# A change to a kernel

A Trainium2 kernel in raw Bass. Each change is traced through the code before it is run; then its result is given, and at the end why.

## The inputs

From the reference program:

~~~python
D_MODEL = 1024
BATCH = 1
SEQ = 256
DEPTH = 1
HEAD_DIM = 64
MIX_WIDTH = D_MODEL
A_WIDTH = D_MODEL // 4
A_HEADS = A_WIDTH // HEAD_DIM
A_DK = HEAD_DIM
A_DV = HEAD_DIM
B_WIDTH = D_MODEL // 2
B_BLOCKS = B_WIDTH // HEAD_DIM
B_CONV = 4
LRU_C = 8.0
C_WIDTH = MIX_WIDTH - A_WIDTH - B_WIDTH
C_HEADS = C_WIDTH // HEAD_DIM
C_DV = HEAD_DIM
C_DK = C_DV // 2
C_GATE_RANK = 16
C_GATE_NORM = 16.0
CHUNK = 64
D_FF = 2688
FFN_CONV = 3
EPS = 1e-6
F_FLOOR = 1e-20
IN_SIZES = (A_HEADS * A_DK, A_HEADS * A_DK, A_HEADS * A_DV, A_HEADS * A_DV,
            B_WIDTH, B_WIDTH,
            C_HEADS * C_DK, C_HEADS * C_DK, C_WIDTH, C_WIDTH, C_GATE_RANK)
IN_SPLITS = tuple(int(s) for s in np.cumsum(IN_SIZES)[:-1])
IN_COLS = int(sum(IN_SIZES))
DEPTH_2 = 2
BLK = 128
GRID_W = 64
WIN_HEADS = 4
WIN_KV_HEADS = 2
WINDOW = 128
MLA_HEADS = 4
MLA_Q_RANK = 256
MLA_KV_RANK = 128
MLA_NOPE = 64
MLA_ROPE = 32
MLA_V = 64
AX_HEADS = 4
AX_KV_HEADS = 2
DIFF_HEADS = 4
DIFF_QK = 32
def setup_inputs(seed=0):
    out = dict(first_inputs(seed))
    for name, value in second_inputs(seed + 1).items():
        if name != "x":
            out[name + "_2"] = value
    return out
def setup_inputs(seed=0):
    import zlib
    import numpy as np
    out = dict(_drawn_inputs(seed))
    spreads = {}
    factors = {'hgrn_norm': 3.765,
     'rg_b_a': 8.0,
     'rg_b_x': 4.866,
     'gla_b_gate': 4.128,
     'gla_norm': 3.719,
     'win_sink_2': 8.0,
     'mla_q_norm_2': 8.0,
     'mla_kv_norm_2': 8.0,
     'ax_q_norm_2': 8.0,
     'ax_k_norm_2': 8.0,
     'diff_subln_2': 8.0}
    for name, (base, spread) in spreads.items():
        noise = np.random.default_rng([zlib.crc32(name.encode()), seed]).standard_normal(out[name].shape)
        drawn = base * np.exp(spread * noise) if base else spread * noise
        out[name] = jnp.asarray(drawn.astype(out[name].dtype))
    for name, factor in factors.items():
        out[name] = (out[name] * factor).astype(out[name].dtype)
    return out
~~~

## The kernel

This version passes the check below. Parts that the changes do not touch are left out, as marked.

~~~python
from contextlib import ExitStack
import numpy as np
import concourse.bass as bass
from concourse import mybir
from concourse.alu_op_type import AluOpType as ALU
F32 = mybir.dt.float32
BF16 = mybir.dt.bfloat16
I32 = mybir.dt.int32
F32R = mybir.dt.float32r
ACT = mybir.ActivationFunctionType
X = mybir.AxisListType.X
P = 128
S = 256
M = S // P
D = 1024
KD = D // P
HALF = 512
HD = 64
# ... lines 19 to 35 left out
MLA_Q, MLA_KV, MLA_KR = 512, 768, 896
AX_Q, AX_V = 928, 1312
DF_Q, DF_K, DF_V = 1440, 1696, 1952
NOPE, ROPE = 64, 32
DFF2 = 2816
FT2 = DFF2 // P
EPS2 = 1e-5
ALPHA = float((2 * LAYERS) ** 0.25)
WCOLS = 256
def constants():
# ... lines 46 to 51 left out
    win = np.where(dist <= 128, -slopes[:4, None, None] * dist, np.float32(-1e30)).astype(np.float32)
    dif = (-slopes[4:, None, None] * dist).astype(np.float32)
# ... lines 54 to 60 left out
    cm, sm = angles(pos, ROPE)
# ... lines 62 to 85 left out
def program(nc, A, C, out):
    ctx = ExitStack()
    with ctx:
# ... lines 89 to 91 left out
        bank = [ctx.enter_context(nc.psum_tensor(f"bank{i}", [P, HALF], F32)) for i in range(8)]
# ... lines 93 to 96 left out
        c_pe, c_act, c_dve, c_pool = (counter(n) for n in ("pe_steps", "act_steps", "dve_steps", "pool_steps"))
# ... lines 98 to 113 left out
        def need(eng, *marks):
            best = {}
            for c, v in marks:
                best[id(c)] = (c, max(v, best.get(id(c), (c, 0))[1]))
            for c, v in best.values():
                if v > 0:
                    eng.wait_ge(c.sem, v)
        def did(eng, ins):
            return {id(pe): c_pe, id(act): c_act, id(dve): c_dve, id(pool): c_pool}[id(eng)].tick(ins)
# ... lines 123 to 140 left out
        proj = sb("proj", [P, M, IN2])
        act32 = sb("act32", [P, 2, S])
        actTh = sb("actTh", [P, 2, S], F32R)
        actTl = sb("actTl", [P, 2, S], F32R)
        nonlin = sb("nonlin", [P, 2, S])
        conv = sb("conv", [P, 2, S])
        ident = sb("ident", [P, P])
# ... lines 148 to 154 left out
        stats = sb("stats", [P, M, 2, 6])
        mv = sb("mv", [P, M, 2])
        ms = sb("ms", [P, M])
        sd = sb("sd", [P, M])
        rs = sb("rs", [P, M])
        nmr = sb("nmr", [P, M])
        gbo = sb("gbo", [P, M, D])
        big = sb("big", [P, 12900])
# ... lines 163 to 177 left out
        def bc(ap, axis, count):
            shape = list(ap.shape)
            shape.insert(axis, count)
            return ap.unsqueeze(axis).to_broadcast(shape)
        def all_partitions(ap1d, width):
            return ap1d.rearrange("(a n) -> a n", a=1).to_broadcast([P, width])
        ring_state = {"next": 0, "staged_free": [[], []], "split_free": [[], []], "dn_staged_free": [[], []], "dn_split_free": [[], []]}
# ... lines 185 to 188 left out
        def prepare(dram, width=WCOLS):
            i = ring_state["next"]
            ring_state["next"] = 1 - i
            need(sp, *ring_state["staged_free"][i])
            v = st_gu[i][:, :].rearrange("p (k n) -> p k n", k=KD)
            ld = c_gu[i].tick(sp.dma_start(v[:, :, 0:width], dram.rearrange("(k p) n -> p k n", p=P)), 16)
            hv = hi_gu[i][:, :].rearrange("p (k n) -> p k n", k=KD)
            lv = lo_gu[i][:, :].rearrange("p (k n) -> p k n", k=KD)
            need(act, ld, *ring_state["split_free"][i])
            h = c_gu_hi[i].tick(act.activation(hv[:, :, 0:width], v[:, :, 0:width], ACT.Copy))
            need(dve, h)
# ... lines 200 to 235 stand in the diff
                ps, hi, lo = bank[b][:, 0:S], xTh[:, k, :], xTl[:, k, :]
                if bias:
                    full = act32[:, k % 2, :]
                    e = (dve, act)[k % 2]
                    need(e, t, *tmp_free[k % 2])
                    if e is dve:
                        f = did(dve, dve.tensor_scalar(full, ps, gain(k), bias(k), ALU.mult, ALU.add))
                    else:
                        f = did(act, act.activation(full, ps, ACT.Identity, scale=gain(k), bias=bias(k)))
                    freed[k % 2] = [f]
                    need(act, f)
                    h = did(act, act.activation(hi, full, ACT.Copy))
                    need(dve, h, f)
                    d = did(dve, dve.tensor_tensor(lo, full, hi.bitcast(F32), ALU.subtract))
                    tmp_free[k % 2] = (d,)
                else:
                    need(act, t)
                    h = did(act, act.activation(hi, ps, ACT.Copy, scale=gain(k)) if gain else act.activation(hi, ps, ACT.Copy))
                    need(dve, h)
                    if gain:
                        d = dve.scalar_tensor_tensor(out=lo, in0=ps, scalar=gain(k), in1=hi.bitcast(F32), op0=ALU.mult, op1=ALU.subtract)
                    else:
                        d = dve.tensor_tensor(lo, ps, hi.bitcast(F32), ALU.subtract)
                    d = did(dve, d)
                    freed[k % 2] = [d]
# ... lines 261 to 288 stand in the diff
                for m in range(M):
                    k = did(pool, pool.tensor_tensor(x[:, m, :], n[:, m, :], gb[:, 0, :], ALU.mult))
                    if bias:
                        need(pool, k)
                        k = did(pool, pool.tensor_tensor(x[:, m, :], x[:, m, :], gb[:, 1, :], ALU.add))
                done = [*done, k]
            return done
        def token_chunk(prepared, out_of, ready):
            slot, split, width, hv, lv = prepared
            need(pe, split, *ready)
            for m in range(M):
                ms_ = slice(m * P, (m + 1) * P)
# ... lines 301 to 303 left out
            ring_state["split_free"][slot] = [t]
# ... lines 305 to 329 left out
        def ffn(gate_w, up_w, down_w, tiles, ready, convolved):
# ... lines 331 to 339 left out
            def split_next(it, t, which):
                if which == "gu":
                    act.wait_ge(c_gu[t].sem, at(c_gu[t], it * 32 + 32))
                    act.wait_ge(c_up.sem, at(c_up, it * 2 + t + 1))
                    act.activation(hi_gu[t][:, :], st_gu[t][:, :], ACT.Copy).then_inc(c_gu_hi[t].sem, 1)
                    dve.wait_ge(c_gu_hi[t].sem, at(c_gu_hi[t], it + 1))
                    dve.tensor_tensor(lo_gu[t][:, :], st_gu[t][:, :], hi_gu[t][:, :].bitcast(F32), ALU.subtract).then_inc(c_gu_lo[t].sem, 1)
                else:
                    act.wait_ge(c_dn[t].sem, at(c_dn[t], it * 16 + 16))
                    act.wait_ge(c_down.sem, at(c_down, it * 2 + t + 1))
                    act.activation(hi_dn[t][:, :], st_dn[t][:, :], ACT.Copy).then_inc(c_dn_hi[t].sem, 1)
                    dve.wait_ge(c_dn_hi[t].sem, at(c_dn_hi[t], it + 1))
                    dve.tensor_tensor(lo_dn[t][:, :], st_dn[t][:, :], hi_dn[t][:, :].bitcast(F32), ALU.subtract).then_inc(c_dn_lo[t].sem, 1)
            def turn(it, here, ahead):
# ... lines 354 to 360 left out
                for t in range(here):
# ... lines 362 to 369 left out
                    if convolved:
                        tap_at = (lambda tap: parc[:, tap, bass.ds(it * 2 + t, 1)])
                        act.activation(conv[:, t, :], g[:, 0:S], ACT.Identity, scale=tap_at(2), bias=tap_at(3)).then_inc(c_conv.sem, 1)
                        for tap in (1, 0):
# ... lines 374 to 376 left out
                            dve.scalar_tensor_tensor(out=cs, in0=g[:, 0:S - lag], scalar=tap_at(tap), in1=cs,
                                                     op0=ALU.mult, op1=ALU.add).then_inc(c_conv.sem, 1)
                        act.wait_ge(c_conv.sem, at(c_conv, (it * 2 + t) * 3 + 3))
                        act.activation(nonlin[:, t, :], conv[:, t, :], ACT.Gelu_apprx_tanh).then_inc(c_gelu.sem, 1)
                    else:
                        act.activation(nonlin[:, t, :], g[:, 0:S], ACT.Silu).then_inc(c_gelu.sem, 1)
                    dve.wait_ge(c_gelu.sem, at(c_gelu, it * 2 + t + 1))
                    dve.wait_ge(c_up.sem, at(c_up, it * 2 + t + 1))
                    dve.scalar_tensor_tensor(out=act32[:, t, :], in0=nonlin[:, t, :], scalar=1.0 if convolved else 0.5,
                                             in1=u[:, 0:S], op0=ALU.mult, op1=ALU.mult).then_inc(c_prod.sem, 1)
                    act.wait_ge(c_prod.sem, at(c_prod, it * 2 + t + 1))
                    act.activation(actTh[:, t, :], act32[:, t, :], ACT.Copy).then_inc(c_ahi.sem, 1)
                    dve.wait_ge(c_ahi.sem, at(c_ahi, it * 2 + t + 1))
                    dve.tensor_tensor(actTl[:, t, :], act32[:, t, :], actTh[:, t, :].bitcast(F32), ALU.subtract).then_inc(c_alo.sem, 1)
                    if t < ahead:
                        split_next(it, t, "gu")
                for t in range(here):
                    pe.wait_ge(c_alo.sem, at(c_alo, it * 2 + t + 1))
                    pe.wait_ge(c_dn_lo[t].sem, at(c_dn_lo[t], it))
                    for m in range(M):
                        for h in range(2):
                            hs = slice(h * HALF, (h + 1) * HALF)
                            ts = slice(m * P, (m + 1) * P)
                            i = mm3(bank[2 * m + h][:, :], (actTh[:, t, ts], actTl[:, t, ts]), (hi_dn[t][:, hs], lo_dn[t][:, hs]),
                                    False, False, skip_group_check=True)
# ... lines 402 to 407 stand in the diff
            if tiles % 2:
                turn(tiles // 2, 1, 0)
            for t in range(2):
                uses = (tiles + 1 - t) // 2 - 1
                for cs, per in ((c_gu, 32), (c_dn, 16), (c_gu_hi, 1), (c_dn_hi, 1), (c_gu_lo, 1), (c_dn_lo, 1)):
                    cs[t].n += per * uses
            for c, per in ((c_gate, 1), (c_up, 1), (c_down, 1), (c_gelu, 1), (c_prod, 1), (c_ahi, 1), (c_alo, 1), (c_conv, 3 if convolved else 0)):
# ... lines 415 to 418 left out
            ring_state.update(next=0, staged_free=[[(c_gu_lo[i], c_gu_lo[i].n)] for i in range(2)], split_free=[[t], [t]],
                              dn_staged_free=[[(c_dn_lo[i], c_dn_lo[i].n)] for i in range(2)], dn_split_free=[[t], [t]])
            return [t]
        def layer(l):
            at = 0
            gv = {}
            for name, width in (("mla_q_norm_2", 256), ("mla_kv_norm_2", 128), ("ax_q_norm_2", 64), ("ax_k_norm_2", 64),
                                ("diff_subln_2", 64), ("win_sink_2", 4)):
                gv[name] = gains[:, at:at + width]
                c_gain2.tick(act.dma_start(gv[name], all_partitions(A[name][l], width)), 16)
# ... lines 429 to 433 left out
            gains_in = c_gain2.tick(act.dma_start(gv["init"], all_partitions(C["lam_init"][l], 2)), 16)
# ... lines 435 to 439 left out
            ln_ok = did(dve, dve.tensor_copy(lnT[:, :, :].rearrange("p a b -> p (a b)"), bank[4][:, 0:48]))
# ... lines 441 to 457 left out
            done = norm(summed, ALPHA, EPS2, True, lambda k: lnT[:, 0, k:k + 1], lambda k: lnT[:, 3, k:k + 1], token_gain=gb_in)
            pool_done = done[-1:]
            freed = [list(done), list(done)]
            chunk_ok = []
            for ci, c0 in enumerate(starts):
# ... lines 463 to 468 left out
                k2_ = did(act, act.activation(proj[:, 1, c0:c0 + width], bank[b0 + 1][:, 0:width], ACT.Copy))
                freed[ci % 2] = [k1, k2_]
                chunk_ok += [k1, k2_]
                if ci + 2 < len(starts):
                    prepared.append(w_in_chunk(ci + 2))
            W2o = A["w_out_2"][l]
            out_ahead = [prepare(W2o[:, c * WCOLS:(c + 1) * WCOLS]) for c in range(2)]
            wuq3 = st_dn[0][:, 0:768].rearrange("p (k n) -> p k n", k=2)
            wukv2 = st_dn[1][:, 0:HALF]
            need(sp, *ring_state["dn_staged_free"][0], *ring_state["dn_staged_free"][1])
            uq_in = c_uq.tick(sp.dma_start(wuq3, A["mla_w_uq_2"][l].rearrange("(k p) n -> p k n", p=P)), 16)
            ukv_in = c_uq.tick(sp.dma_start(wukv2, A["mla_w_ukv_2"][l]), 16)
            gb_in = ln_rows(1, pool_done)
            need(dve, gains_in)
            lp = gv["lam"].rearrange("p (a b) -> p a b", a=4)
            lsum, lexp, lam = small[:, 0, 0:2], small[:, 1, 0:2], small[:, 2, 0:1]
            k = did(dve, dve.tensor_tensor(sq2[:, 0:64].rearrange("p (a b) -> p a b", a=2), lp[:, 0:4:2, :], lp[:, 1:4:2, :], ALU.mult))
            need(dve, k)
            k = did(dve, dve.tensor_reduce(lsum, sq2[:, 0:64].rearrange("p (a b) -> p a b", a=2), X, ALU.add))
            need(act, k)
            k = did(act, act.activation(lexp, lsum, ACT.Exp))
            need(dve, k)
            k = did(dve, dve.tensor_tensor(lam, lexp[:, 0:1], lexp[:, 1:2], ALU.subtract))
            need(dve, k)
# ... lines 493 to 579 stand in the diff
                if kind == "win":
                    return ([(lambda m, h=h: proj[:, m, WIN_Q + h * HD:WIN_Q + (h + 1) * HD]) for h in range(4)],
                            [(lambda m, h=h: proj[:, m, WIN_K + h * HD:WIN_K + (h + 1) * HD]) for h in range(2)], HD)
                if kind == "mla":
                    return ([(lambda m, h=h: mq[:, m, h, :]) for h in range(4)], [(lambda m, h=h: mkk[:, m, h, :]) for h in range(4)], 96)
                if kind == "ax":
                    return ([(lambda m, h=h: proj[:, m, AX_Q + h * HD:AX_Q + (h + 1) * HD]) for h in range(4)],
# ... lines 587 to 613 stand in the diff
            out_col = {"win": 0, "mla": 256, "ax": 512, "dif": 768}
            cat = proj
            v_of = {"win": (proj, WIN_V), "mla": (n, 768), "ax": (proj, AX_V), "dif": (proj, DF_V)}
            om = [gbo[:, m, :] for m in range(M)]
            st = {}
# ... lines 619 to 626 stand in the diff
                q_, k_ = sets[si]
                i2 = u % 2
                need(pe, ready_t[kind], *bank_s[i2])
                for z in range(2):
                    if kind == "dif":
                        r0, qh, kh, dim = 32 * z, pr, pr, 32
                    else:
                        r0, qh, dim = 0, 2 * pr + z, (96 if kind == "mla" else HD)
                        kh = qh if kind == "mla" else pr
                    i = pe.matmul(bank[i2][:, z * S:(z + 1) * S], q_[r0:r0 + dim, qh, m * P:(m + 1) * P], k_[r0:r0 + dim, kh, :],
                                  start=True, stop=True)
                    if kind == "dif" and z == 0:
                        need(pe, did(pe, i))
                t = did(pe, i)
                if u + 1 == len(units) or units[u + 1][0] != kind:
                    set_reads[si] = (t,)
                s3 = bank[i2][:, :].rearrange("p (a b) -> p a b", a=2)
                p3 = pb[:, i2, :].rearrange("p (a b) -> p a b", a=2)
                nm, sm, rr = small[:, 4 + i2, 0:2], small[:, 6 + i2, 0:2], small[:, 8 + i2, 0:2]
                scale = {"win": 1.0, "dif": 1.0, "ax": SCALE_C, "mla": SCALE_B}[kind]
                need(dve, t, *pb_read[i2])
                if kind in ("win", "dif"):
                    bias = win_bias[:, m, 2 * pr:2 * pr + 2, :] if kind == "win" else bc(dif_bias[:, m, pr, :], 1, 2)
                    k = did(dve, dve.scalar_tensor_tensor(out=p3, in0=s3, scalar=SCALE_A if kind == "win" else SCALE_D, in1=bias,
                                                          op0=ALU.mult, op1=ALU.add))
                    bank_s[i2] = (k,)
                    src = p3
# ... lines 654 to 656 left out
                k = did(dve, dve.tensor_reduce(nm, src, X, ALU.max, negate=True))
                need(dve, k)
                if kind == "win":
                    k = did(dve, dve.tensor_tensor(nm, nm, nsink[:, 2 * pr:2 * pr + 2], ALU.min))
# ... lines 661 to 693 stand in the diff
                t = did(pe, i)
                pb_read[i2] = (t,)
                need(act, t, *ptb_read[i2])
# ... lines 697 to 710 stand in the diff
                    for kt in range(M):
                        i = pe.matmul(bank[b][:, z * HD:(z + 1) * HD], ptb[:, i2, (2 * z + kt) * P:(2 * z + kt + 1) * P],
                                      vb[:, kt, v0 + vh * HD:v0 + (vh + 1) * HD], start=(kt == 0), stop=(kt == 1))
                t = did(pe, i)
                ptb_read[i2] = (t,)
                need(dve, t)
                if kind == "dif":
                    o0 = out_col[kind] + pr * HD
                    k = did(dve, dve.tensor_copy(om[m][:, o0:o0 + HD], bank[b][:, 0:HD]))
# ... lines 720 to 725 stand in the diff
                return k
# ... lines 727 to 741 stand in the diff
                need(dve, (c_dve, c_dve.n))
                k = did(dve, dve.tensor_tensor(sq2[:, 0:256], d3, d3, ALU.mult))
                need(dve, k)
                k = did(dve, dve.tensor_reduce(hq[:, m, 0:4], sq2[:, 0:256].rearrange("p (h d) -> p h d", d=HD), X, ALU.add))
            need(dve, k)
            k = did(dve, dve.tensor_scalar(hq[:, :, 0:4], hq[:, :, 0:4], 1.0 / HD, EPS2, ALU.mult, ALU.add))
            need(act, k)
            k = did(act, act.activation(hq[:, :, 0:4], hq[:, :, 0:4], ACT.Sqrt))
            need(dve, k)
            k = did(dve, dve.reciprocal(hq[:, :, 0:4], hq[:, :, 0:4]))
            need(dve, k)
            k = did(dve, dve.tensor_scalar(hq[:, :, 0:4], hq[:, :, 0:4], gv["init"][:, 1:2], None, ALU.mult))
            need(dve, k)
            for m in range(M):
                d3 = om[m][:, 768:1024].rearrange("p (h d) -> p h d", d=HD)
# ... lines 757 to 763 stand in the diff
            summed = ffn(*swiglu_weights(1), FT2, done, False)
            gb_in = ln_rows(2, done[-1:])
            norm(summed, ALPHA, EPS2, True, lambda k: lnT[:, 2, k:k + 1], lambda k: lnT[:, 5, k:k + 1], token_gain=gb_in)
        def scatter_rows(dst_rows, at, dram1d, count):
            c_row.tick(pool.dma_start(dst_rows[at:at + count, :], dram1d.rearrange("(a n) -> a n", n=P)), 16)
        ident_in = c_ident.tick(sp.dma_start(ident[:, :], C["ident"]), 16)
# ... lines 770 to 772 left out
        ig = proj[:, :, 0:D]
# ... lines 774 to 784 left out
        gain_bc = proj[:, 0, 1552:2064].rearrange("p (a b) -> p a b", a=2)
# ... lines 786 to 875 left out
        def copy_by(eng, dst, scale=None):
# ... lines 877 to 1002 left out
        for lev in range(len(LEVELS) + 1):
# ... lines 1004 to 1027 left out
            for kt, qt, dst in pairs:
# ... lines 1029 to 1039 left out
                for b in range(4):
                    w = len(BANK_HEADS[b])
                    o = scoreT[dst][:, BANK_SLOT[b]:BANK_SLOT[b] + w, :]
                    p3 = bank[bs[b]][:, 0:w * P].rearrange("p (a b) -> p a b", a=w)
# ... lines 1044 to 1065 left out
        sq = dd[:, 0:512]
# ... lines 1067 to 1093 left out
        for j, dst in enumerate((0, 1, 6, 7)):
            b = 4 + j
            for m in range(M):
                i = pe.transpose(bank[b][:, m * P:(m + 1) * P], o_tok[:, m, j * P:(j + 1) * P], ident[:, :])
            t = did(pe, i)
            need(act, t)
            k = did(act, act.activation(xTh[:, dst, :], bank[b][:, 0:S], ACT.Copy))
            need(dve, k)
            k = did(dve, dve.tensor_tensor(xTl[:, dst, :], bank[b][:, 0:S], xTh[:, dst, :].bitcast(F32), ALU.subtract))
# ... lines 1103 to 1108 left out
        hT_ok = norm(summed, 1.0, EPS1, False, lambda k: col("norm_ffn", k), None)
        summed = ffn(*geglu, FT1, hT_ok, True)
        norm(summed, 1.0, EPS1, False, lambda k: col("norm_final", k), None, token_gain=g_in)
        c2 = Carve()
        win_bias, dif_bias = c2(M, 4, S), c2(M, 4, S)
# ... lines 1114 to 1127 stand in the diff
        fresh_counters()
        sp.dma_start(win_bias, C["win_bias"]).then_inc(c_par.sem, 16)
        sp.dma_start(dif_bias, C["dif_bias"]).then_inc(c_par.sem, 16)
        sp.dma_start(rope, C["rope"].rearrange("p m a b -> p m (a b)")).then_inc(c_par.sem, 16)
        sp.wait_ge(c_par.sem, 48)
# ... lines 1133 to 1140 left out
_INS = ["x", "norm_mix", "w_in", "hgrn_lower_bounds", "hgrn_norm", "rg_conv_w", "rg_conv_b", "rg_w_a", "rg_b_a", "rg_w_x",
        "rg_b_x", "rg_lambda", "gla_w_gate_up", "gla_b_gate", "gla_norm", "w_out", "norm_ffn", "ffn_w_gate", "ffn_w_val",
        "ffn_conv_w", "ffn_conv_b", "ffn_w_down", "norm_final", "w_in_2", "win_sink_2", "mla_q_norm_2", "mla_w_uq_2",
        "mla_kv_norm_2", "mla_w_ukv_2", "ax_q_norm_2", "ax_k_norm_2", "diff_lambda_2", "diff_subln_2", "w_out_2",
# ... lines 1145 to 1162 left out
~~~

## The check

Each version is built for the chip and then run in the instruction-level simulator with its race detector on. The run must end, and the outputs must be finite and agree with the reference within bounds. A version can fail by a data race, a semaphore race, a deadlock, NaN or inf, wrong values, a read of memory that it has not written, or a refusal by the build. The simulator fills memory that was never written with NaN and refuses most reads of bytes that still belong to an earlier tile. The race detector takes semaphore waits and drains, with what follows from them, as order. Queue order serves between TensorE's matmuls and transposes, except in the row-tile case below; on another engine it does not order a compute instruction's write after an earlier compute instruction's read, whatever the distance. It also counts as data races, when nothing orders them, two engines on one PSUM bank and 32-partition quadrant, reads included; two matmuls from different row tiles of one tiling mode into one bank and quadrant; and two Pool instructions in which different Q7 cores both read or both write the same 16 partitions, the cores being counted from each operand's start partition. A wait on an engine's compute instruction covers its earlier compute instructions. Most reads of SBUF or PSUM bytes last written under another tensor's name are refused, padding included.

## Change 1, to the kernel above

~~~diff
--- before.py
+++ after.py
@@ -200,36 +200,13 @@
             lo = c_gu_lo[i].tick(dve.tensor_tensor(lv[:, :, 0:width], v[:, :, 0:width], hv[:, :, 0:width].bitcast(F32), ALU.subtract))
             ring_state["staged_free"][i] = [lo]
             return i, lo, width, hv, lv
-        def stats_and_rstd(m, eps, centred, y_done):
-            need(dve, *y_done)
-            for h in range(2):
-                k = did(dve, dve.bn_stats(stats[:, m, h, :], x[:, m, h * HALF:(h + 1) * HALF]))
-            need(dve, k)
-            k = did(dve, dve.bn_aggr(mv[:, m, :], stats[:, m, :, :].rearrange("p a b -> p (a b)")))
-            need(dve, k)
-            if centred:
-                k = did(dve, dve.tensor_scalar(ms[:, m:m + 1], mv[:, m, 1:2], eps, None, ALU.add))
-            else:
-                k = did(dve, dve.scalar_tensor_tensor(out=ms[:, m:m + 1], in0=mv[:, m, 0:1], scalar=mv[:, m, 0:1],
-                                                      in1=mv[:, m, 1:2], op0=ALU.mult, op1=ALU.add))
-                need(dve, k)
-                k = did(dve, dve.tensor_scalar(ms[:, m:m + 1], ms[:, m:m + 1], eps, None, ALU.add))
-            need(act, k)
-            k = did(act, act.activation(sd[:, m:m + 1], ms[:, m:m + 1], ACT.Sqrt))
-            need(dve, k)
-            k = did(dve, dve.reciprocal(rs[:, m:m + 1], sd[:, m:m + 1]))
-            if centred:
-                need(dve, k)
-                k = did(dve, dve.scalar_tensor_tensor(out=nmr[:, m:m + 1], in0=mv[:, m, 0:1], scalar=-1.0,
-                                                      in1=rs[:, m:m + 1], op0=ALU.mult, op1=ALU.mult))
-            return k
         def transpose_tiles(src, gain, bias, src_done, extra=()):
             done = []
             freed = [list(extra), list(extra)]
             tmp_free = [(), ()]
             for k in range(KD):
                 b = 6 + k % 2
-                need(pe, *freed[k % 2], *src_done)
+                need(pe, *freed[k % 2], *(src_done if len(src_done) < 4 else src_done[2 * (k // 4):2 * (k // 4) + 2]))
                 for m in range(M):
                     t = pe.transpose(bank[b][:, m * P:(m + 1) * P], src[:, m, k * P:(k + 1) * P], ident[:, :])
                 t = did(pe, t)
@@ -261,28 +238,53 @@
                 done.append(d)
             return [done[-1], h]
         def norm(added, alpha, eps, centred, gain, bias, token_gain=None):
-            nd = []
+            act.preload_act_table(ACT.Sqrt)
+            if added:
+                need(dve, *added)
+            yd = []
             for m in range(M):
-                yd = []
                 if added:
-                    need(dve, *added)
                     for h in range(2):
                         xs = x[:, m, h * HALF:(h + 1) * HALF]
                         yd.append(did(dve, dve.scalar_tensor_tensor(out=xs, in0=xs, scalar=alpha, in1=bank[2 * m + h][:, :],
                                                                     op0=ALU.mult, op1=ALU.add)))
-                k = stats_and_rstd(m, eps, centred, yd)
-                e = (act, dve)[m]
-                need(e, k)
-                if e is dve:
-                    if centred:
-                        i = dve.tensor_scalar(n[:, m, :], x[:, m, :], rs[:, m:m + 1], nmr[:, m:m + 1], ALU.mult, ALU.add)
+                for h in range(2):
+                    need(dve, *yd[2 * m + h:2 * m + h + 1])
+                    k = did(dve, dve.bn_stats(stats[:, m, h, :], x[:, m, h * HALF:(h + 1) * HALF]))
+            for m in range(M):
+                need(dve, k)
+                did(dve, dve.bn_aggr(mv[:, m, :], stats[:, m, :, :].rearrange("p a b -> p (a b)")))
+            k = (c_dve, c_dve.n)
+            need(dve, k)
+            if centred:
+                k = did(dve, dve.tensor_scalar(ms[:, :], mv[:, :, 1], eps, None, ALU.add))
+            else:
+                k = did(dve, dve.tensor_tensor(ms[:, :], mv[:, :, 0], mv[:, :, 0], ALU.mult))
+                need(dve, k)
+                k = did(dve, dve.scalar_tensor_tensor(out=ms[:, :], in0=ms[:, :], scalar=eps, in1=mv[:, :, 1], op0=ALU.add, op1=ALU.add))
+            need(act, k)
+            k = did(act, act.activation(sd[:, :], ms[:, :], ACT.Sqrt))
+            need(dve, k)
+            k = did(dve, dve.reciprocal(rs[:, :], sd[:, :]))
+            if centred:
+                need(dve, k)
+                k = did(dve, dve.scalar_tensor_tensor(out=nmr[:, :], in0=mv[:, :, 0], scalar=-1.0, in1=rs[:, :], op0=ALU.mult, op1=ALU.mult))
+            need(act, k)
+            need(dve, k)
+            nd = []
+            for q in range(2):
+                qs_ = slice(q * HALF, (q + 1) * HALF)
+                for m, e in enumerate((act, dve)):
+                    if e is dve:
+                        if centred:
+                            i = dve.tensor_scalar(n[:, m, qs_], x[:, m, qs_], rs[:, m:m + 1], nmr[:, m:m + 1], ALU.mult, ALU.add)
+                        else:
+                            i = dve.tensor_scalar(n[:, m, qs_], x[:, m, qs_], rs[:, m:m + 1], None, ALU.mult)
+                    elif centred:
+                        i = act.activation(n[:, m, qs_], x[:, m, qs_], ACT.Identity, scale=rs[:, m:m + 1], bias=nmr[:, m:m + 1])
                     else:
-                        i = dve.tensor_scalar(n[:, m, :], x[:, m, :], rs[:, m:m + 1], None, ALU.mult)
-                elif centred:
-                    i = act.activation(n[:, m, :], x[:, m, :], ACT.Identity, scale=rs[:, m:m + 1], bias=nmr[:, m:m + 1])
-                else:
-                    i = act.activation(n[:, m, :], x[:, m, :], ACT.Copy, scale=rs[:, m:m + 1])
-                nd.append(did(e, i))
+                        i = act.activation(n[:, m, qs_], x[:, m, qs_], ACT.Copy, scale=rs[:, m:m + 1])
+                    nd.append(did(e, i))
             done = transpose_tiles(n, gain, bias, nd)
             if token_gain:
                 need(pool, token_gain, *nd, *done)
@@ -402,6 +404,7 @@
                     i.then_inc(c_down.sem, 1)
                 for t in range(ahead):
                     split_next(it, t, "dn")
+            act.preload_act_table(ACT.Gelu_apprx_tanh if convolved else ACT.Silu)
             with nc.Fori(0, tiles // 2 - 1) as it:
                 turn(it, 2, 2)
             turn(tiles // 2 - 1, 2, tiles % 2)
@@ -493,87 +496,96 @@
             lam_ok = did(dve, dve.tensor_tensor(lam, lam, gv["init"][:, 0:1], ALU.add))
             nsink = small[:, 3, 0:4]
             sink_ok = did(dve, dve.tensor_scalar(nsink, gv["win_sink_2"], -1.0, None, ALU.mult))
-            need(act, *chunk_ok, gains_in)
-            need(dve, *chunk_ok)
-            for m in range(M):
-                did(act, act.activation(cn[:, m, 0:256], proj[:, m, MLA_Q:MLA_Q + 256], ACT.Square, accum_out=hq[:, m, 0:1]))
-                k = did(act, act.activation(cn[:, m, 256:384], proj[:, m, MLA_KV:MLA_KV + 128], ACT.Square, accum_out=hq[:, m, 1:2]))
-                need(dve, k)
-                need(dve, (c_dve, c_dve.n))
-                k = did(dve, dve.tensor_tensor(sq2, proj[:, m, AX_Q:AX_Q + 384], proj[:, m, AX_Q:AX_Q + 384], ALU.mult))
-                need(dve, k)
-                k = did(dve, dve.tensor_reduce(hq[:, m, 2:8], sq2.rearrange("p (h d) -> p h d", d=HD), X, ALU.add))
-            need(dve, k)
-            hr = hq[:, :, 8:16]
-            did(dve, dve.tensor_scalar(hr[:, :, 0:1], hq[:, :, 0:1], 1.0 / 256, EPS2, ALU.mult, ALU.add))
-            did(dve, dve.tensor_scalar(hr[:, :, 1:2], hq[:, :, 1:2], 1.0 / 128, EPS2, ALU.mult, ALU.add))
-            k = did(dve, dve.tensor_scalar(hr[:, :, 2:8], hq[:, :, 2:8], 1.0 / HD, EPS2, ALU.mult, ALU.add))
-            need(act, k)
-            k = did(act, act.activation(hr, hr, ACT.Sqrt))
-            need(dve, k)
-            k = did(dve, dve.reciprocal(hr, hr))
-            need(dve, k)
-            for m in range(M):
-                did(dve, dve.scalar_tensor_tensor(out=cn[:, m, 0:256], in0=proj[:, m, MLA_Q:MLA_Q + 256], scalar=hr[:, m, 0:1],
-                                                  in1=gv["mla_q_norm_2"], op0=ALU.mult, op1=ALU.mult))
-                cn_ok = did(dve, dve.scalar_tensor_tensor(out=cn[:, m, 256:384], in0=proj[:, m, MLA_KV:MLA_KV + 128],
-                                                          scalar=hr[:, m, 1:2], in1=gv["mla_kv_norm_2"], op0=ALU.mult, op1=ALU.mult))
-            for m in range(M):
-                axh = proj[:, m, AX_Q:AX_Q + 384].rearrange("p (h d) -> p h d", d=HD)
-                k = did(dve, dve.tensor_tensor(axh, axh, bc(hr[:, m, 2:8], 2, HD), ALU.mult))
-                need(dve, k)
-                did(dve, dve.tensor_tensor(axh[:, 0:4], axh[:, 0:4], bc(gv["ax_q_norm_2"], 1, 4), ALU.mult))
-                k = did(dve, dve.tensor_tensor(axh[:, 4:6], axh[:, 4:6], bc(gv["ax_k_norm_2"], 1, 2), ALU.mult))
-            tf = {6: (), 7: ()}
-            for j in range(3):
-                b = 6 + j % 2
-                need(pe, cn_ok, *tf[b])
-                for m in range(M):
-                    i = pe.transpose(bank[b][:, m * P:(m + 1) * P], cn[:, m, j * P:(j + 1) * P], ident[:, :])
-                t = did(pe, i)
-                need(act, t)
-                ct_ok = did(act, act.activation(cT[:, j, :], bank[b][:, 0:S], ACT.Copy))
-                tf[b] = (ct_ok,)
-            need(pe, ct_ok, uq_in, ukv_in, *freed[0], *freed[1])
-            for m in range(M):
-                for k_ in range(2):
-                    pe.matmul(bank[m][:, 0:384], cT[:, k_, m * P:(m + 1) * P], wuq3[:, k_, :], start=(k_ == 0), stop=(k_ == 1))
-                i = pe.matmul(bank[2 + m][:, :], cT[:, 2, m * P:(m + 1) * P], wukv2, start=True, stop=True)
-            t = did(pe, i)
-            ring_state["dn_staged_free"] = [[t], [t]]
             mq = n[:, :, 0:384].rearrange("p m (h d) -> p m h d", d=96)
             mkk = n[:, :, 384:768].rearrange("p m (h d) -> p m h d", d=96)
             mv_ = n[:, :, 768:1024].rearrange("p m (h d) -> p m h d", d=HD)
-            need(act, t, *done)
-            need(dve, t, *done)
-            for m in range(M):
-                k = did(act, act.activation(n[:, m, 0:384], bank[m][:, 0:384], ACT.Copy))
-                kv4 = bank[2 + m][:, :].rearrange("p (h d) -> p h d", d=128)
+            hr = hq[:, :, 8:16]
+            mark = {}
+            tr_free = {6: tuple(done), 7: tuple(done)}
+            def sums_of_squares():
+                need(act, *chunk_ok, gains_in)
+                for m in range(M):
+                    did(act, act.activation(cn[m][:, 0:256], proj[:, m, MLA_Q:MLA_Q + 256], ACT.Square, accum_out=hq[:, m, 0:1]))
+                    k = did(act, act.activation(cn[m][:, 256:384], proj[:, m, MLA_KV:MLA_KV + 128], ACT.Square, accum_out=hq[:, m, 1:2]))
+                mark["sq"] = k
+                for m in range(M):
+                    need(dve, (c_dve, c_dve.n))
+                    k = did(dve, dve.tensor_tensor(sq2, proj[:, m, AX_Q:AX_Q + 384], proj[:, m, AX_Q:AX_Q + 384], ALU.mult))
+                    need(dve, k)
+                    k = did(dve, dve.tensor_reduce(hq[:, m, 2:8], sq2.rearrange("p (h d) -> p h d", d=HD), X, ALU.add))
+            def rstd():
+                need(dve, mark["sq"], (c_dve, c_dve.n))
+                did(dve, dve.tensor_scalar(hr[:, :, 0:1], hq[:, :, 0:1], 1.0 / 256, EPS2, ALU.mult, ALU.add))
+                did(dve, dve.tensor_scalar(hr[:, :, 1:2], hq[:, :, 1:2], 1.0 / 128, EPS2, ALU.mult, ALU.add))
+                k = did(dve, dve.tensor_scalar(hr[:, :, 2:8], hq[:, :, 2:8], 1.0 / HD, EPS2, ALU.mult, ALU.add))
+                need(act, k)
+                mark["sd"] = did(act, act.activation(hr, hr, ACT.Sqrt))
+            def latents():
+                need(dve, mark["sd"])
+                k = did(dve, dve.reciprocal(hr, hr))
+                need(dve, k)
+                for m in range(M):
+                    did(dve, dve.scalar_tensor_tensor(out=cn[m][:, 0:256], in0=proj[:, m, MLA_Q:MLA_Q + 256], scalar=hr[:, m, 0:1],
+                                                      in1=gv["mla_q_norm_2"], op0=ALU.mult, op1=ALU.mult))
+                    mark["cn"] = did(dve, dve.scalar_tensor_tensor(out=cn[m][:, 256:384], in0=proj[:, m, MLA_KV:MLA_KV + 128],
+                                                                   scalar=hr[:, m, 1:2], in1=gv["mla_kv_norm_2"], op0=ALU.mult, op1=ALU.mult))
+            def axial_gains():
+                need(pool, *chunk_ok, mark["cn"])
+                for m in range(M):
+                    axh = proj[:, m, AX_Q:AX_Q + 384].rearrange("p (h d) -> p h d", d=HD)
+                    k = did(pool, pool.tensor_tensor(axh, axh, bc(hr[:, m, 2:8], 2, HD), ALU.mult))
+                    need(pool, k)
+                    did(pool, pool.tensor_tensor(axh[:, 0:4], axh[:, 0:4], bc(gv["ax_q_norm_2"], 1, 4), ALU.mult))
+                    did(pool, pool.tensor_tensor(axh[:, 4:6], axh[:, 4:6], bc(gv["ax_k_norm_2"], 1, 2), ALU.mult))
+            def latents_T():
+                for j in range(3):
+                    b = 6 + j % 2
+                    need(pe, mark["cn"], *tr_free[b])
+                    for m in range(M):
+                        i = pe.transpose(bank[b][:, m * P:(m + 1) * P], cn[m][:, j * P:(j + 1) * P], ident[:, :])
+                    t = did(pe, i)
+                    need(act, t)
+                    mark["cT"] = did(act, act.activation(cT[:, j, :], bank[b][:, 0:S], ACT.Copy))
+                    tr_free[b] = (mark["cT"],)
+            def up_projections(m):
+                need(pe, mark["cT"], uq_in, ukv_in, *tr_free[6], *tr_free[7])
+                for k_ in range(2):
+                    pe.matmul(bank[6][:, 0:384], cT[:, k_, m * P:(m + 1) * P], wuq3[:, k_, :], start=(k_ == 0), stop=(k_ == 1))
+                t = did(pe, pe.matmul(bank[7][:, :], cT[:, 2, m * P:(m + 1) * P], wukv2, start=True, stop=True))
+                ring_state["dn_staged_free"] = [[t], [t]]
+                need(act, t, *done)
+                k = did(act, act.activation(n[:, m, 0:384], bank[6][:, 0:384], ACT.Copy))
+                tr_free[6] = (k,)
+                kv4 = bank[7][:, :].rearrange("p (h d) -> p h d", d=128)
                 did(act, act.activation(mkk[:, m, :, 0:NOPE], kv4[:, :, 0:NOPE], ACT.Copy))
-                mla_copied = did(act, act.activation(mv_[:, m, :, :], kv4[:, :, NOPE:128], ACT.Copy))
-            need(dve, mla_copied)
-            def rotate(m, a, b_, cosv, sinv, heads, tmp):
-                t1, t2 = tmp[:, m, 0, 0:16 * heads].rearrange("p (h d) -> p h d", d=16), tmp[:, m, 1, 0:16 * heads].rearrange("p (h d) -> p h d", d=16)
+                k = did(act, act.activation(mv_[:, m, :, :], kv4[:, :, NOPE:128], ACT.Copy))
+                tr_free[7] = (k,)
+                mark["up"] = k
+            def rotate(m, a, b_, cosv, sinv, heads):
+                t1, t2 = (rt[:, m, z, 0:16 * heads].rearrange("p (h d) -> p h d", d=16) for z in range(2))
                 cv, sv = bc(cosv, 1, heads), bc(sinv, 1, heads)
-                need(dve, (c_dve, c_dve.n))
-                did(dve, dve.tensor_tensor(t1, a, sv, ALU.mult))
-                k = did(dve, dve.tensor_tensor(t2, b_, sv, ALU.mult))
-                need(dve, k)
-                did(dve, dve.tensor_tensor(a, a, cv, ALU.mult))
-                k = did(dve, dve.tensor_tensor(b_, b_, cv, ALU.mult))
-                need(dve, k)
-                did(dve, dve.tensor_tensor(a, a, t2, ALU.subtract))
-                return did(dve, dve.tensor_tensor(b_, b_, t1, ALU.add))
-            for m in range(M):
+                need(pool, (c_pool, c_pool.n))
+                did(pool, pool.tensor_tensor(t1, a, sv, ALU.mult))
+                k = did(pool, pool.tensor_tensor(t2, b_, sv, ALU.mult))
+                need(pool, k)
+                did(pool, pool.tensor_tensor(a, a, cv, ALU.mult))
+                k = did(pool, pool.tensor_tensor(b_, b_, cv, ALU.mult))
+                need(pool, k)
+                did(pool, pool.tensor_tensor(a, a, t2, ALU.subtract))
+                return did(pool, pool.tensor_tensor(b_, b_, t1, ALU.add))
+            def rotations(m):
                 rp = rope[:, m, :].rearrange("p (a b) -> p a b", a=6)
-                rotate(m, mq[:, m, :, 64:80], mq[:, m, :, 80:96], rp[:, 0, :], rp[:, 1, :], 4, rt)
-                kr = proj[:, m, MLA_KR:MLA_KR + 32].rearrange("p (a b) -> p a b", a=2)
-                k = rotate(m, kr[:, 0:1, :], kr[:, 1:2, :], rp[:, 0, :], rp[:, 1, :], 1, rt)
-                need(dve, k)
-                mla_ok = did(dve, dve.tensor_copy(mkk[:, m, :, 64:96], bc(proj[:, m, MLA_KR:MLA_KR + 32], 1, 4)))
                 axh = proj[:, m, AX_Q:AX_Q + 384].rearrange("p (h d) -> p h d", d=HD)
                 for hf in range(2):
-                    ax_ok = rotate(m, axh[:, :, 32 * hf:32 * hf + 16], axh[:, :, 32 * hf + 16:32 * hf + 32], rp[:, 2 + hf, :], rp[:, 4 + hf, :], 6, rt)
+                    mark["ax"] = rotate(m, axh[:, :, 32 * hf:32 * hf + 16], axh[:, :, 32 * hf + 16:32 * hf + 32],
+                                        rp[:, 2 + hf, :], rp[:, 4 + hf, :], 6)
+                kr = proj[:, m, MLA_KR:MLA_KR + 32].rearrange("p (a b) -> p a b", a=2)
+                k = rotate(m, kr[:, 0:1, :], kr[:, 1:2, :], rp[:, 0, :], rp[:, 1, :], 1)
+                need(pool, k, mark["up"])
+                did(pool, pool.tensor_copy(mkk[:, m, :, 64:96], bc(proj[:, m, MLA_KR:MLA_KR + 32], 1, 4)))
+                mark["mla"] = rotate(m, mq[:, m, :, 64:80], mq[:, m, :, 80:96], rp[:, 0, :], rp[:, 1, :], 4)
+            pieces = [sums_of_squares, rstd, latents, axial_gains, latents_T, lambda: up_projections(0), lambda: up_projections(1),
+                      lambda: rotations(0), lambda: rotations(1)]
             sets = [(qT, kT), (qT2, kT2)]
             proj_h = {}
             def views(kind):
@@ -587,27 +599,26 @@
                             [(lambda m, h=h: proj[:, m, AX_Q + 256 + h * HD:AX_Q + 256 + (h + 1) * HD]) for h in range(2)], HD)
                 return ([(lambda m, h=h: proj[:, m, DF_Q + h * HD:DF_Q + (h + 1) * HD]) for h in range(4)],
                         [(lambda m, h=h: proj[:, m, DF_K + h * HD:DF_K + (h + 1) * HD]) for h in range(4)], HD)
-            ready_of = {"win": [*chunk_ok], "mla": [mla_ok, mla_copied], "ax": [ax_ok], "dif": [*chunk_ok]}
             kinds = ["win", "dif", "ax", "mla"]
-            tr_state = {"free": {6: tf[6], 7: tf[7]}, "n": 0}
+            tr_n = [0]
             set_reads = [(), ()]
             def transposes(kind):
                 si = kinds.index(kind) % 2
                 q_, k_ = sets[si]
                 qv, kv, dim = views(kind)
-                need(pe, *ready_of[kind])
+                need(pe, *(chunk_ok if kind in ("win", "dif") else [mark["ax"]] if kind == "ax" else [mark["mla"], mark["up"]]))
                 for dst, vs in ((q_, qv), (k_, kv)):
                     for p0 in range(0, len(vs), 2):
-                        b = 6 + tr_state["n"] % 2
-                        tr_state["n"] += 1
-                        need(pe, *tr_state["free"][b])
+                        b = 6 + tr_n[0] % 2
+                        tr_n[0] += 1
+                        need(pe, *tr_free[b])
                         for z in range(2):
                             for m in range(M):
                                 i = pe.transpose(bank[b][0:dim, (2 * z + m) * P:(2 * z + m + 1) * P], vs[p0 + z](m), ident[:, :])
                         t = did(pe, i)
                         need(act, t, *set_reads[si])
                         e = did(act, act.activation(dst[0:dim, p0:p0 + 2, :], bank[b][0:dim, :].rearrange("p (a b) -> p a b", a=2), ACT.Copy))
-                        tr_state["free"][b] = (e,)
+                        tr_free[b] = (e,)
                 ready_t[kind] = e
             ready_t = {}
             units = [(kind, m, pr) for kind in kinds for pr in range(4 if kind == "dif" else 2) for m in range(M)]
@@ -619,8 +630,9 @@
             bank_s, bank_t, bank_o = {0: (), 1: ()}, {2: (), 3: ()}, {4: (), 5: ()}
             for d_ in (bank_s, bank_t, bank_o):
                 for b in d_:
-                    d_[b] = (mla_copied, ln_ok)
+                    d_[b] = (*freed[0], *freed[1], ln_ok)
             pb_read, ptb_read = [(), ()], [(), ()]
+            rr_done = {}
             def stage0(u):
                 kind, m, pr = units[u]
                 si = kinds.index(kind) % 2
@@ -661,33 +673,37 @@
                 elif scale != 1.0:
                     k = did(dve, dve.tensor_scalar(nm, nm, scale, None, ALU.mult))
                 need(act, k, *pb_read[i2])
+                if kind == "win":
+                    ex = small[:, 10 + i2, 0:2]
+                    for z in range(2):
+                        did(act, act.activation(ex[:, z:z + 1], nm[:, z:z + 1], ACT.Exp, bias=gv["win_sink_2"][:, 2 * pr + z:2 * pr + z + 1]))
                 for z in range(2):
                     k = did(act, act.activation(p3[:, z, :], src[:, z, :], ACT.Exp, scale=scale, bias=nm[:, z:z + 1], accum_out=sm[:, z:z + 1]))
                 if kind in ("ax", "mla"):
                     bank_s[i2] = (k,)
+                st[u] = k
+            def stage1(u):
+                kind, m, pr = units[u]
+                i2 = u % 2
+                maps = 1 if kind == "dif" else 2
+                b = 2 + i2
+                p3 = pb[:, i2, :].rearrange("p (a b) -> p a b", a=2)
+                sm, rr = small[:, 6 + i2, 0:2], small[:, 8 + i2, 0:2]
+                k = st[u]
+                need(dve, k, *bank_o[4 + i2])
                 if kind == "win":
-                    ex = small[:, 10 + i2, 0:2]
-                    for z in range(2):
-                        k = did(act, act.activation(ex[:, z:z + 1], nm[:, z:z + 1], ACT.Exp, bias=gv["win_sink_2"][:, 2 * pr + z:2 * pr + z + 1]))
-                    need(dve, k)
-                    k = did(dve, dve.tensor_tensor(sm, sm, ex, ALU.add))
-                need(dve, k)
-                k = did(dve, dve.reciprocal(rr, sm))
+                    k2_ = did(dve, dve.tensor_tensor(sm, sm, small[:, 10 + i2, 0:2], ALU.add))
+                    need(dve, k2_)
+                k2_ = rr_done[i2] = did(dve, dve.reciprocal(rr, sm))
                 if kind == "dif":
-                    need(dve, k)
+                    need(dve, k2_)
                     k = did(dve, dve.tensor_scalar(rr[:, 1:2], rr[:, 1:2], lam, None, ALU.mult))
                     need(dve, k)
                     k = did(dve, dve.tensor_scalar(p3[:, 1, :], p3[:, 1, :], rr[:, 1:2], None, ALU.mult))
                     need(dve, k)
                     k = did(dve, dve.scalar_tensor_tensor(out=p3[:, 0, :], in0=p3[:, 0, :], scalar=rr[:, 0:1], in1=p3[:, 1, :],
                                                           op0=ALU.mult, op1=ALU.subtract))
-                st[u] = k
-            def stage1(u):
-                kind, m, pr = units[u]
-                i2 = u % 2
-                maps = 1 if kind == "dif" else 2
-                b = 2 + i2
-                need(pe, st[u], *bank_t[b])
+                need(pe, k, *bank_t[b])
                 for z in range(maps):
                     for kt in range(M):
                         i = pe.transpose(bank[b][:, (2 * z + kt) * P:(2 * z + kt + 1) * P], pb[:, i2, z * S + kt * P:z * S + (kt + 1) * P], ident[:, :])
@@ -697,14 +713,13 @@
                 w = 2 * maps * P
                 k = did(act, act.activation(ptb[:, i2, 0:w], bank[b][:, 0:w], ACT.Copy))
                 bank_t[b] = (k,)
-                st[u] = (st[u], k)
+                st[u] = k
             def stage2(u):
                 kind, m, pr = units[u]
                 i2 = u % 2
                 maps = 1 if kind == "dif" else 2
                 b = 4 + i2
-                sdone, k = st[u]
-                need(pe, k, *bank_o[b])
+                need(pe, st[u], *bank_o[b])
                 vb, v0 = v_of[kind]
                 for z in range(maps):
                     vh = {"win": pr, "ax": pr, "mla": 2 * pr + z, "dif": pr}[kind]
@@ -720,6 +735,7 @@
                 else:
                     o0 = out_col[kind] + 2 * pr * HD
                     rr = small[:, 8 + i2, 0:2]
+                    need(dve, rr_done[i2])
                     k = did(dve, dve.tensor_tensor(om[m][:, o0:o0 + P].rearrange("p (a b) -> p a b", a=2),
                                                    bank[b][:, 0:P].rearrange("p (a b) -> p a b", a=2), bc(rr, 2, HD), ALU.mult))
                 bank_o[b] = (k,)
@@ -727,15 +743,19 @@
             need(dve, lam_ok, sink_ok)
             need(act, sink_ok)
             transposes("win")
-            for u in range(len(units) + 1):
-                if 1 <= u:
+            for u in range(len(units) + 2):
+                if u < len(units):
+                    stage0(u)
+                    if u + 3 < len(units) and units[u + 3][0] not in ready_t:
+                        while pieces and units[u + 3][0] in ("ax", "mla"):
+                            pieces.pop(0)()
+                        transposes(units[u + 3][0])
+                if 1 <= u <= len(units):
                     stage1(u - 1)
-                if u < len(units):
-                    if u + 1 < len(units) and units[u + 1][0] not in ready_t:
-                        transposes(units[u + 1][0])
-                    stage0(u)
-                if 1 <= u:
-                    o_ok = stage2(u - 1)
+                if 2 <= u:
+                    o_ok = stage2(u - 2)
+                if pieces:
+                    pieces.pop(0)()
             need(dve, o_ok)
             for m in range(M):
                 d3 = om[m][:, 768:1024]
@@ -757,7 +777,7 @@
                 k = did(dve, dve.tensor_tensor(d3, d3, bc(hq[:, m, 0:4], 2, HD), ALU.mult))
                 need(dve, k)
                 k = did(dve, dve.tensor_tensor(d3, d3, bc(gv["diff_subln_2"], 1, 4), ALU.mult))
-            ct = transpose_tiles(gbo, None, None, [k], extra=(*tr_state["free"][6], *tr_state["free"][7]))
+            ct = transpose_tiles(gbo, None, None, [k], extra=(*tr_free[6], *tr_free[7]))
             summed = out_product(W2o, out_ahead, [*ct, *[z for d_ in (bank_s, bank_t) for v in d_.values() for z in v]])
             ffn_ahead(*swiglu_weights(1))
             done = norm(summed, ALPHA, EPS2, True, lambda k: lnT[:, 1, k:k + 1], lambda k: lnT[:, 4, k:k + 1], token_gain=gb_in)
@@ -1114,14 +1134,13 @@
         rope = c2(M, 6 * 16)
         qT, kT = c2(4, S), c2(4, S)
         qT2, kT2 = c2(4, S), c2(4, S)
-        flat = gbo[:, :, :].rearrange("p a b -> p (a b)")
-        cn = flat[:, 0:768].rearrange("p (a b) -> p a b", a=M)
-        cT = flat[:, 768:1536].rearrange("p (a b) -> p a b", a=3)
+        cT = c2(3, S)
         pb = c2(2, 512)
         ptb = c2(2, 512)
         small = c2(16, 8)
         sq2 = c2(384)
-        rt = flat[:, 1536:1920].rearrange("p (a b c) -> p a b c", a=M, b=2)
+        cn = [t_[:, :, :].rearrange("p a b -> p (a b)")[:, 0:384] for t_ in (conv, nonlin)]
+        rt = act32[:, :, :].rearrange("p a b -> p (a b)")[:, 0:384].rearrange("p (a b c) -> p a b c", a=M, b=2)
         gains = c2(256 + 128 + 64 + 64 + 64 + 4 + 128 + 2)
         hq = c2(M, 16)
         SCALE_A, SCALE_B, SCALE_C, SCALE_D = HD ** -0.5, (NOPE + ROPE) ** -0.5, HD ** -0.5, 32 ** -0.5
~~~

### Trace

1. Hunks in order.
- `stats_and_rstd` removed; the `transpose_tiles` wait picks two marks of four by `k // 4` (PE, banks 6/7).
- `norm`: statistics for both m together in `stats`, `mv`, `ms`, `sd`, `rs`, `nmr`; `n` written in two column halves; an ACT table preload.
- `ffn`: a table preload before the loop.
- `layer`: MLA/axial preparation becomes nine `pieces`; the up-projections move from banks 0-3 to 6/7; axial gains and rotations move from DVE to Pool.
- `transposes` takes `tr_free`/`tr_n`; the initial marks of banks 0-5 become `freed` and `ln_ok`.
- `stage0`/`stage1`/`stage2`: sink exponentials stay in stage 0, normalisation goes to stage 1, and stage 2 lags two units.
- Carving: `cT` goes to `big`, `cn` to `conv`/`nonlin`, `rt` to `act32`.

2. `norm`, values. With `yd` filled as (m,h), `yd[2 * m + h:2 * m + h + 1]` is exactly the write of the x half that `bn_stats` reads. `bn_aggr` waits for the last `bn_stats`, which covers all four. Then `k = (c_dve, c_dve.n)` covers both aggregates. `ms[:, :]` is [P,2], as is `mv[:, :, 1]`. The uncentred path gives (mean² + eps) + var; before, it was (mean² + var) + eps. `nmr` = -mean·rs waits on the reciprocal. Before the `n` writes both engines wait on that last k. The same-engine gaps all carry waits.

3. Does the halved `n` pair up with the transposes? `nd` is [act m0 q0, dve m1 q0, act m0 q1, dve m1 q1]. For k=0..3 the slice is `nd[0:2]`, columns 0-511; k=4 takes `nd[2:4]`, columns 512-1023; k=7 the same. PE therefore waits for both rows before each half. The first use of bank 6 has `extra=()`, but the ACT and DVE marks cover every earlier access of those engines to banks 6/7. The caller with `gbo` passes one mark and takes the whole list. Pool's overwrite of x waits on `*nd`.

4. Space in `big`, in floats: 2048+2048 biases, 192 rope, 2048+2048 q/k sets = 8384; cT 768 → 9152; pb and ptb 2048 → 11200; small 128, sq2 384 → 11712; gains 710 → 12422; hq 32 → 12454. The tensor has 12900, leaving 446 floats, or 1784 bytes. `conv` and `nonlin` hold 512 floats against 384 for `cn`; `rt` needs 2·2·96 = 384 of `act32`'s 512. Nothing overflows.

5. Are the borrowed tensors still in use? `act32` was last used by norm's biased transposes. Its final DVE subtract follows ACT's reads through `need(dve, h, f)`, and Pool's first `rt` write follows `need(pool, *chunk_ok, mark["cn"])`, a later DVE mark. The next `act32` writes, in the following norm, come after PE waited on `mark["mla"]`, Pool's last rotation, and DVE/ACT waited on PE. For `conv`/`nonlin`, ACT's Square waits on `chunk_ok` first, after the earlier FFN's readers. DVE's overwrite of `cn` follows `need(dve, mark["sq"], ...)`. Both 384-column outputs are fully written before PE reads them, under the same tensor names.

6. The removed `need(dve, *chunk_ok)`: DVE reads `proj` in `sums_of_squares`. That piece pops at the end of u=0, after `stage0(0)`, where `need(dve, t, *pb_read[i2])` waits for a PE matmul issued after `transposes("win")` waited on `chunk_ok`. The order follows transitively. ACT in `stage0(0)` reads `gv["win_sink_2"]` before the piece's `need(act, *chunk_ok, gains_in)`; `need(act, sink_ok)` reaches it through DVE's `need(dve, gains_in)`.

7. Loop timetable: win units 0-3, dif 4-11, ax 12-15, mla 16-19. Pieces pop at u=0..8: sums, rstd, latents, axial gains, latents_T, up0, up1, rot0, rot1. At u=1 `units[4]` brings dif's transposes into set 1. At u=9 `units[12]` brings ax into set 0; `set_reads[0]` was set at u=3, and `mark["ax"]` exists since u=8. At u=13 mla goes into set 1, whose `set_reads` was recorded at u=11. No KeyError, no early overwrite.

8. Parity hazards: stage0(u), stage1(u-1), stage2(u-2) run in that order, and stage0(u) shares i2 with stage2(u-2). Take u=2.
- `rr` row 8 is written by stage1(0) at u=1 and read by stage2(0) at u=2; stage1(2) rewrites it at u=3 after `need(dve, k, *bank_o[4 + i2])`, where bank_o[4] is stage2(0)'s DVE read. `rr_done[0]` is still stage1(0)'s mark.
- `sm` row 6: stage0(2)'s accumulator waits on a DVE k issued after stage1(0)'s reciprocal. `ex` row 10 is ordered by the same wait, since stage 0 puts it after `need(act, k, *pb_read[i2])`.
- `nm` row 4: DVE's write in stage0(2) follows stage1(0)'s wait on `st[0]`, ACT's last reader.
- `pb`: stage0(2) waits `pb_read[0]`, stage1(0)'s transposes, which themselves follow the dif rescaling.
- `ptb`: stage1(2) at u=3 waits `ptb_read[0]`, set by stage2(0) at u=2.
At u=20, stage1(19) and stage2(18) run; at u=21 only stage2(19), giving `o_ok`.

9. Banks. Scores use 0/1, transposes 2/3, outputs 4/5, each waiting on its prior evacuation. Banks 6/7 are shared by `latents_T`, `up_projections` and `transposes` through `tr_free`. `up_projections(0)` waits on both; ACT evacuates bank 6 as one copy and bank 7 as two, the later being recorded. `up_projections(1)` waits on those. Initially `tuple(done)` holds the last DVE and ACT marks of the norm's transposes. The second accumulation matmul in bank 6 follows its first, with no other `start` there between. Bank 7 gets [P,512], one bank.

10. Pool operands: all are in SBUF (`proj`, `hr`, gains, `rope`, `rt`, `n`); the Trainium skill's PSUM page bars Pool from PSUM, and none is named. Each `rotate` starts with `need(pool, (c_pool, c_pool.n))`, and both later pairs wait, so t1/t2 are complete and a is not overwritten before t1 read it. `mq` and `mkk` follow `mark["up"]`; `kr` needs only `chunk_ok`. Every operand starts at partition 0, so no cores differ. `hr` is written before `mark["cn"]`; the gains arrive by way of DVE. Rope's load wait is on SP and the following lines are left out; Pool hangs behind DVE, whose own bias reads come from the same load group.

11. Deadlock: each mark is taken from an instruction already emitted, so waits point backwards only. The `while pieces` drain is not needed at u=9. The closures' late-bound `done` is rebound only after the loop.

12. `preload_act_table` has no shown definition; it names functions the kernel already activates and touches no listed memory, and the one in `ffn` stands before that function's own `nc.Fori`.

13. Weighing: no unordered pair, stale read or bank clash was found. The riskiest new access is the `rr` rewrite in stage 1 against stage 2's read two units back, closed by `need(dve, k, *bank_o[4 + i2])`. Residual doubt lies in left-out lines and the preload call. The forecast is a pass.

Verdict before the run: it passes the check (chance of passing: 88 in 100).

### Result

The version passed the check.

## Why change 1 passed

A near version failed with a data race:

~~~text
RaceCondition: Single-core race (core 0)
READ(big) without proper synchronization with prior op WRITE(big) which is DVE instruction #635, but this READ is only synchronized with DVE instructions through #634.
Prior Instruction I-4944 : DVE Reciprocal wait:S[dve_steps]>=163 out=[dt.float32@big_set+11272:[[12900, 128], [1, 2]]] in=[dt.float32@big_set+11256:[[12900, 128], [1, 2]]]  update:S[dve_steps]++1
Current Instruction I-4967 : DVE TensorTensor wait:S[pe_steps]>=106 out=[dt.float32@gbo_set+1408:[[2048, 128], [1, 128]]] in=[dt.float32@bank5_set:[[512, 128], [1, 128]], dt.float32@big_set+11272:[[12900, 128], [1, 2], [0, 64]]] op=AluOpType.mult  update:S[dve_steps]++1
~~~

From that version to this one:

~~~diff
--- before.py
+++ after.py
@@ -633,4 +633,5 @@
                     d_[b] = (*freed[0], *freed[1], ln_ok)
             pb_read, ptb_read = [(), ()], [(), ()]
+            rr_done = {}
             def stage0(u):
                 kind, m, pr = units[u]
@@ -694,5 +695,5 @@
                     k2_ = did(dve, dve.tensor_tensor(sm, sm, small[:, 10 + i2, 0:2], ALU.add))
                     need(dve, k2_)
-                k2_ = did(dve, dve.reciprocal(rr, sm))
+                k2_ = rr_done[i2] = did(dve, dve.reciprocal(rr, sm))
                 if kind == "dif":
                     need(dve, k2_)
@@ -735,4 +736,5 @@
                     o0 = out_col[kind] + 2 * pr * HD
                     rr = small[:, 8 + i2, 0:2]
+                    need(dve, rr_done[i2])
                     k = did(dve, dve.tensor_tensor(om[m][:, o0:o0 + P].rearrange("p (a b) -> p a b", a=2),
                                                    bank[b][:, 0:P].rearrange("p (a b) -> p a b", a=2), bc(rr, 2, HD), ALU.mult))
~~~

The weakest place is `rr`, a DVE result that DVE itself reads one stage later. In the earlier kernel `st[u]` held the reciprocal's mark outside "dif", and PE's `need(pe, st[u], *bank_t[b])` carried it to stage 2. Now PE waits on ACT's exponential, so `need(dve, t)` no longer implies the reciprocal.

In mid-loop, `stage0(u)` runs between the two with waits on later DVE marks. `stage1(19)` at u=20 still waits on `bank_o[5]`, which covers reciprocal 18. After reciprocal 19 no such wait is left.

`need(dve, rr_done[i2])` supplies it. The near version lacks exactly that. Its message names the pair: 11272 = 11200 + 9·8 is `rr` for odd units. `bank5` and gbo offset 1408 = 1024 + 384 give "mla", m=1, pr=1, unit 19, the last. "Only synchronized ... through #634" fits `stage2(17)` (likely), with the reciprocal as #635.

The rule is in the message and in the Trainium skill's VectorE page: the DRAIN does not make a same-engine read after a write safe.

On a chip. No chip run of this version is shown, and a pass in the simulator leaves that open.

The trace in hindsight. The forecast was right. Step 8 came nearest, noting that `rr_done[0]` "is still stage1(0)'s mark", but it tested u=2, where `stage0` already orders the pair, and not unit 19. Step 13 named the `rr` rewrite and closed it with `need(dve, k, *bank_o[4 + i2])`; that guards write after read, while the near version failed read after write, closed by `need(dve, rr_done[i2])`. One false step: step 7, "`mark["ax"]` exists since u=8": `rotations(0)` sets it at u=7, and u=8 gives the final mark. The space sum agrees with the message: `small` starts at 11200. Steps 10 (rope load) and 12 (preload) rested on unseen lines; the pass settles both for the simulator.

To carry over. When a same-engine result moves to a later pipeline stage and the cross-engine wait no longer passes through its producer, check the reader's wait on the last unit, where later units' waits have run out.
